# A change to a kernel

A Trainium2 kernel in raw Bass. Each change is traced through the code before it is run; then its result is given, and at the end why.

## The inputs

From the reference program:

~~~python
D_MODEL = 1024
BATCH = 1
SEQ = 256
DEPTH = 2
HEAD_DIM = 64
NSA_HEADS = 8
NSA_KV_HEADS = 2
NSA_GROUP = NSA_HEADS // NSA_KV_HEADS
MOBA_HEADS = 8
MIX_WIDTH = (NSA_HEADS + MOBA_HEADS) * HEAD_DIM
ROT_DIM = HEAD_DIM // 4
ROPE_THETA = 500000.0
CMP_LEN = 32
CMP_STRIDE = 16
CMP_HIDDEN = 256
SLC_BLOCK = 64
SLC_TOPN = 16
WINDOW = 512
MOBA_BLOCK = 256
MOBA_TOPK = 3
Q_BLOCK = 128
SLC_CHUNK = 128
MOBA_CHUNK = 32
D_FF = 2816
EPS = 1e-6
NEG = -1e30
FORCE_BONUS = 1e4
NSA_Q_COLS = NSA_HEADS * HEAD_DIM
NSA_KV_COLS = 3 * 2 * NSA_KV_HEADS * HEAD_DIM
NSA_GATE_COLS = NSA_HEADS * 3
MOBA_COLS = 3 * MOBA_HEADS * HEAD_DIM
IN_COLS = NSA_Q_COLS + NSA_KV_COLS + NSA_GATE_COLS + MOBA_COLS
A_HEADS = 8
IDX_HEADS = 4
IDX_DIM = 64
TOPK_MAX = 256
B_HEADS = 4
B_VDIM = 2 * HEAD_DIM
D_A = A_HEADS * HEAD_DIM
D_B = B_HEADS * B_VDIM
FFN_HIDDEN = -(-8 * D_MODEL // (3 * 256)) * 256
ROPE_THETA_2 = 10000.0
DENSE_Q_BLOCK = 128
SPARSE_Q_BLOCK = 32
POS_OFFSET_MAX = 4096
def setup_inputs(seed=0):
    out = dict(first_inputs(seed))
    for name, value in second_inputs(seed + 1).items():
        if name != "x":
            out[name + "_2"] = value
    return out
def setup_inputs(seed=0):
    import zlib
    import numpy as np
    out = dict(_drawn_inputs(seed))
    spreads = {}
    factors = {'pos_ck': 4.485,
     'norm_ffn2': 2.704,
     'a_q_norm_2': 8.0,
     'a_k_norm_2': 8.0,
     'idx_k_norm_2': 3.909,
     'b_q_norm_2': 6.398,
     'b_k_norm_2': 6.788,
     'b_subln_2': 3.718,
     'ffn_norm_2': 2.725}
    for name, (base, spread) in spreads.items():
        noise = np.random.default_rng([zlib.crc32(name.encode()), seed]).standard_normal(out[name].shape)
        drawn = base * np.exp(spread * noise) if base else spread * noise
        out[name] = __import__('jax').numpy.asarray(drawn.astype(out[name].dtype))
    for name, factor in factors.items():
        out[name] = (out[name] * factor).astype(out[name].dtype)
    return out
~~~

## The kernel

This version passes the check below. Parts that the changes do not touch are left out, as marked.

~~~python
import math
from contextlib import ExitStack
import concourse.bass as bass
from concourse import mybir
import numpy as np
ALU = mybir.AluOpType
ACT = mybir.ActivationFunctionType
AX = mybir.AxisListType
F32 = mybir.dt.float32
F32R = mybir.dt.float32r
I32 = mybir.dt.int32
P = 128
SEQ = 256
TT_ = SEQ // P
DM = 1024
KC = DM // P
DFF = 2816
FT = DFF // 256
DH = 64
# ... lines 20 to 24 left out
SLOTS = 4
UNIT = 2048
# ... lines 27 to 32 left out
U_UP, U_DOWN, U_OUT = 2 * FT, FT, 4
# ... lines 34 to 51 left out
class Stream:
    def __init__(self, base):
        self.base = base
    def slot(self, p):
        return (self.base + p) % SLOTS
    def index(self, p, it=0):
        return it * SLOTS + (self.base + p)
    def loads(self, p, it=0):
        return (it + ((self.base + p) // SLOTS + 1)) * 32
    def used(self, p, it=0):
        return self.index(p, it) + 1 + SLOTS
    def freed(self, p, it=0):
# ... lines 64 to 68 left out
def build(nc, I, out):
    L = DEPTH
    with ExitStack() as ctx:
        def sb(name, shape, dt=F32):
            return ctx.enter_context(nc.sbuf_tensor(name, shape, dt))
        def sem(name):
            return ctx.enter_context(nc.semaphore(name))
        raw = sb("raw", [P, SLOTS, UNIT])
        w_hi = sb("w_hi", [P, SLOTS, UNIT], F32R)
# ... lines 78 to 85 stand in the diff
        with ExitStack() as r:
            def rb(name, shape, dt=F32):
                return r.enter_context(nc.sbuf_tensor(name, shape, dt))
            proj1 = rb("proj1", [P, 2, IN1])
            tt1 = rb("tt1", [P, 18, SEQ])
# ... lines 91 to 95 left out
            pcT = rb("pcT", [P, SEQ])
        with ExitStack() as r:
            proj2 = rb("proj2", [P, 2, IN2])
            tt2 = rb("tt2", [P, 11, SEQ])
        with ExitStack() as r:
            before_yb = r.enter_context(nc.sbuf_tensor("before_yb", [P, 1860], F32))
            yb_hi = r.enter_context(nc.sbuf_tensor("yb_hi", [P, 4, SEQ], F32R))
# ... lines 103 to 109 left out
        att = sb("att", [P, 2304])
        ident = sb("ident", [P, P])
# ... lines 112 to 119 left out
        rstd = sb("rstd", [P, 4])
# ... lines 121 to 127 left out
        rot_end = sb("rot_end", [P, 512])
# ... lines 129 to 137 left out
        par_end = sb("par_end", [P, 720])
        kcT = sb("kcT", [P, 2, 16])
        gates1 = sb("gates1", [P, 2, 24])
        cmp_max = sb("cmp_max", [P, 16])
        pos_i = sb("pos_i", [P, 2], I32)
        pos_f = sb("pos_f", [P, 2])
        inv_f = sb("inv_f", [P, 32])
        cs2 = sb("cs2", [P, 2, 2, 32])
        rg = sb("rg", [P, 5, 4, 2, 32])
        row_gain = rg[:, :, :, :, :].rearrange("p a b c d -> p (a b c d)")[:, 0:DM]
        rope_tmp = rg[:, :, :, :, :].rearrange("p a b c d -> p (a b c d)")[:, DM:DM + 256]
        ms = sb("ms", [P, 66])
# ... lines 150 to 155 stand in the diff
        rot_tmp = [proj2[:, 0, GATES2 + DM + 512 * k:GATES2 + DM + 512 * k + 512] for k in range(2)]
        twice2 = att[:, 2048:2304].rearrange("p (i e d) -> p i e d", i=2, e=2)
        sil = att[:, 0:1024].rearrange("p (b i n) -> p b i n", b=2, i=2)
        gg = att[:, 1024:2048].rearrange("p (b i n) -> p b i n", b=2, i=2)
        pair_p = att[:, 0:1536].rearrange("p (b e n) -> p b e n", b=2, e=2)
        pair_pT = (att[:, 1536:2304].rearrange("p (e n) -> p e n", e=2), xn[:, :, 0:384])
# ... lines 162 to 164 left out
        flat = att[:, 992:992 + 960].rearrange("p (k c g n) -> p k c g n", k=2, c=16, g=2)
        ps = ctx.enter_context(nc.psum_tensor("ps", [P, 8, 512], F32))
# ... lines 167 to 169 left out
        units_used = sem("units_used")
# ... lines 171 to 182 left out
        consts_ready = sem("consts_ready")
# ... lines 184 to 187 left out
        x_ready = sem("x_ready")
        final_scaled = sem("final_scaled")
        squares = sem("squares")
        mean_sq = sem("mean_sq")
        roots = sem("roots")
        rstd_ready = sem("rstd_ready")
        xn_ready = sem("xn_ready")
# ... lines 195 to 200 stand in the diff
        gT_hi_done = sem("gT_hi_done")
        gT_ready = sem("gT_ready")
        down_done = sem("down_done")
        up_half_done = sem("up_half_done")
        proj_act = sem("proj_act")
# ... lines 206 to 284 left out
        def sparse_items(k, n=1):
            return proj2[:, k // 4, 1860 + SEQ * (k % 4):1860 + SEQ * (k % 4) + SEQ * n]\
# ... lines 287 to 297 left out
        ITEM2 = [8, 10, 0, 2, 4, 6, 11, 13, 15, 17]
        TBANK2 = [4, 5, 6, 7, 6, 7, 7, 7, 7, 7]
        NEGATED1, NEGATED2 = (6, 9, 10), (4, 5, 8, 9)
        PARTS = ((0, 0), (0, 1), (1, 0), (1, 1))
        FIRST_PARTS = ((0, 0), (1, 0), (0, 1), (1, 1))
# ... lines 303 to 308 stand in the diff
        STAGE_BANKS_YB = (None, 6, None, 7)
        STAGE_BANKS_UP = (4, 6, 5, 7)
        HEAD_NORMS = ((0, 1792, 64, 2), (1, 1860, 32, 3), (2, 2372, 48, 4), (3, 0, 0, 0), (5, 512, 16, 1))
        relu = xn[:, :, 0:384]
        h1 = tt1[0:60, 14:16, :].rearrange("p a n -> p (a n)").rearrange("p (k n) -> p k n", k=2)
# ... lines 314 to 321 left out
        def _(sp):
            def load(st, p, pieces, it=0):
                sp.wait_ge(units_split, st.freed(p, it))
                assert len(pieces) == 2
                for dst, src in pieces:
                    sp.dma_start(dst, src).then_inc(loaded[st.slot(p)], 16)
# ... lines 328 to 334 left out
                def tile(t, pt, it=0):
                    for j in range(2):
                        p = pt + j
                        load(st, p, [
                            (slot4(st, p)[:, :, 256 * k:256 * k + 256],
                             w[bass.ds(l, 1), 512 * j:512 * j + 512, bass.ds(t * 256 + off, 256)]
                             .rearrange("a (c p) m -> p (a c) m", p=P))
                            for k, (w, off) in enumerate(((wg, 0), (wu, up_off)))], it)
# ... lines 343 to 421 left out
            for l in range(L):
# ... lines 423 to 426 left out
                for name, m in (("a_q_norm_2", 64), ("a_k_norm_2", 64), ("idx_k_norm_2", 64), ("b_q_norm_2", 64),
                                ("b_k_norm_2", 64), ("b_subln_2", 128), ("diff_lambda_2", 256), ("lam_init", 2)):
                    src = I[name][bass.ds(l, 1)]
                    if name == "diff_lambda_2":
                        src = src.rearrange("a b c -> a (b c)")
                    sp.dma_start(par2[:, at:at + m], src.broadcast_to([P, m])).then_inc(params2_loaded, 16)
# ... lines 433 to 435 left out
                sp.dma_start(proj2[:, 1, GATES2:GATES2 + 2 * DM],
                             I["gate_bias_2"][bass.ds(l, 1)].broadcast_to([P, 2 * DM])).then_inc(bias_loaded, 16)
# ... lines 438 to 445 left out
            for n, (i, c0, m) in enumerate(((0, 0, DM), (1, 0, 512), (1, 512, 512))):
                sp.wait_ge(x_ready, 2 * (7 + 2 * L) + n + 1)
# ... lines 448 to 450 left out
        def _(pool):
            def select(ap, pattern, base, fill, op):
                nc.gpsimd.drain()
                nc.gpsimd.affine_select(out=ap, in_=ap, compare_op=op, fill=fill, base=base, pattern=pattern,
                                        channel_multiplier=1)
            nc.gpsimd.memset(ident[:, :], 0.0)
            select(ident[:, :], [[-1, P]], 0, 1.0, ALU.not_equal)
# ... lines 458 to 463 stand in the diff
            select(causal[:, 0:P], [[-1, P]], 0, -NEG, ALU.is_ge)
            select(causal[:, 2 * P:3 * P], [[-1, P]], 0, -NEG, ALU.is_ge)
            select(cmask[:, :, :], [[P, 2], [-16, 16]], -31, NEG, ALU.is_ge)
            select(cvalid[:, :, :], [[P, 2], [-16, 16]], -31, 0.0, ALU.is_ge)
            nc.gpsimd.drain()
            pool.sem_inc(consts_ready, 1)
# ... lines 470 to 513 left out
            for l in range(L):
                def rotate2(c0, n, tabs, scale=None):
# ... lines 516 to 521 left out
                    if scale is not None:
                        pool.wait_ge(head_sq, scale[1])
# ... lines 524 to 529 left out
                    if scale is not None:
                        pool.wait_ge(head_scale, scale[1])
# ... lines 532 to 570 left out
        def _(act):
            def split(st, p, it=0, m=None, c=4):
                s = st.slot(p)
                act.wait_ge(loaded[s], st.loads(p, it))
                act.wait_ge(units_used, st.freed(p, it))
                src, dst = raw[:, s, :], w_hi[:, s, :]
                if m is not None:
                    src, dst = (a.rearrange("p (c n) -> p c n", c=c)[:, :, 0:m] for a in (src, dst))
                nc.scalar.activation(dst, src, ACT.Copy).then_inc(units_hi, 1)
            def square(X, i, dump=xn, col=0):
                act.wait_ge(x_ready, X * 2 + (i + 1))
# ... lines 582 to 585 left out
            def root(N, m=2):
                act.wait_ge(mean_sq, N + 1)
                nc.scalar.activation(rstd[:, 0:m], ss[:, 0:m], ACT.Sqrt).then_inc(roots, 1)
                act.wait_ge(rstd_ready, N + 1)
            def turned_in(st, S, gain, X, p, banks=STAGE_BANKS):
                stage(S, gain, PARTS[:2], banks=banks)
                square(X, 0)
                split(st, p + 2)
                stage(S, gain, PARTS[2:], first=2, banks=banks)
                square(X, 1)
                squared()
                split(st, p + 3)
            def stage(S, gain=None, parts=PARTS, first=0, banks=STAGE_BANKS):
                for n, (i, g) in enumerate(parts, first):
                    act.wait_ge(stage_T, S + (n + 1))
                    bank = ps[:, banks[2 * i + g], :].rearrange("p (c t) -> p c t", c=4)
                    tok = slice(P * i, P * i + P)
                    if gain is None:
                        o = nc.scalar.activation(aT_hi[:, 4 * g:4 * g + 4, tok], bank, ACT.Copy)
                    else:
                        for c in range(4):
                            o = nc.scalar.activation(aT_hi[:, 4 * g + c, tok], bank[:, c], ACT.Copy,
# ... lines 608 to 634 stand in the diff
                keep(FT - 1, FT - 1)
                act.wait_ge(consts_ready, 1)
                nc.scalar.drain()
                nc.scalar.activation(ms[:, 0:1], ident[:, 0:1], ACT.Sqrt)
                for u in range(U_DOWN - 2):
                    split(st, p0 + U_UP + 2 + u)
                    if u == 4 and aside is not None:
# ... lines 642 to 644 left out
            def tj(T, k, dst, bank, sign=1.0):
                act.wait_ge(tj_done, T + k + 1)
                nc.scalar.activation(dst, ps[:, bank, 0:dst.shape[1] * SEQ]
                                     .rearrange("p (c n) -> p c n", n=SEQ), ACT.Copy, scale=sign).then_inc(tj_act, 1)
# ... lines 649 to 653 left out
            def first_half(j, h):
                act.wait_ge(loaded[j] if h else half_loaded[j], 32)
                part = slice(1024 * h, 1024 * h + 1024)
                nc.scalar.activation(w_hi[:, j, part], raw[:, j, part], ACT.Copy).then_inc(units_hi if h else half_hi, 1)
# ... lines 658 to 661 left out
            for l in range(L):
# ... lines 663 to 684 left out
                T, J, O = l * TJ1, l * PAIRS1, l * 4
                def evac(n):
                    c0, m = WIN1[n]
                    act.wait_ge(tile_half, l * 6 + (n + 1))
                    dst, src = proj1[:, 0, c0:c0 + m], ps[:, BANK1[n][0], 0:m]
                    if n == 1:
                        dst, src = paired(dst), src.rearrange("p (g r d) -> p g r d", g=2, d=DH)
                    nc.scalar.activation(dst, src, ACT.Copy, scale=rstd[:, 0:1]).then_inc(proj_act, 1)
# ... lines 693 to 703 left out
                def probs_turned(k):
# ... lines 705 to 707 left out
                    nc.scalar.activation(pair_pT[k % 2][:, 0, :], ps[:, 6, 0:384], ACT.Copy).then_inc(pair_T_act, 1)
                def out_hi(n, bank, c0, m):
                    nc.scalar.activation(aT_hi[:, n:n + m // SEQ, :], ps[:, bank, c0:c0 + m]
                                         .rearrange("p (c t) -> p c t", t=SEQ), ACT.Copy).then_inc(outT_hi, 1)
# ... lines 712 to 752 left out
                act.wait_ge(units_used, st.used(P1_CK + 3))
# ... lines 754 to 767 left out
                nc.scalar.activation(flat_cex, flat_csc, ACT.Exp, scale=DH ** -0.5).then_inc(c_exp, 1)
# ... lines 769 to 774 left out
                nc.scalar.activation(pcT[:, 0:P], ps[:, 6, 384:512], ACT.Copy).then_inc(cT_ready_act, 1)
# ... lines 776 to 798 left out
            for l in range(L):
                st = stream2(l)
                B = l * STAGES2 + STAGES1 * L
                N, W, T = l * 2 + 6, l * 11, l * TJ2 + TJ1 * L
# ... lines 803 to 828 left out
                def evac_half(n, i):
# ... lines 830 to 832 left out
                    else:
                        act.wait_ge(units_used, st.used(P2_WIN + 2 * n + 1))
                    nc.scalar.activation(proj2[:, i, c0:c0 + m], ps[:, BANK2[n][i], 0:m], ACT.Copy,
                                         scale=rstd[:, i:i + 1]).then_inc(tile_done if i else proj_act, 1)
# ... lines 837 to 873 left out
                def probs_turned(k):
# ... lines 875 to 877 left out
                    nc.scalar.activation(pair_pT[k % 2][:, 0, :], ps[:, 6, 0:384], ACT.Copy).then_inc(pair_T_act, 1)
# ... lines 879 to 903 left out
                if l == 0:
                    for i in range(2):
                        nc.scalar.activation(x[:, i, :], xn[:, i, :], ACT.Copy, scale=rstd[:, 2 + i:3 + i])\
                            .then_inc(x_ready, 1)
# ... lines 908 to 995 left out
        def _(dve):
            V = nc.vector
            def split(st, p, it=0, m=None, c=4):
                s = st.slot(p)
                dve.wait_ge(units_hi, st.index(p, it) + 1)
                a, h, o = raw[:, s, :], w_hi[:, s, :].bitcast(F32), w_lo[:, s, :]
                if m is not None:
                    a, h, o = (v.rearrange("p (c n) -> p c n", c=c)[:, :, 0:m] for v in (a, h, o))
                V.tensor_tensor(o, a, h, ALU.subtract).then_inc(units_split, 1)
            def norm(N):
                dve.wait_ge(squares, N + 1)
                V.tensor_scalar(ss[:, 0:2], ss[:, 0:2], 1.0 / DM, EPS, ALU.mult, ALU.add).then_inc(mean_sq, 1)
                dve.wait_ge(roots, N + 1)
                V.reciprocal(rstd[:, 0:2], rstd[:, 0:2]).then_inc(rstd_ready, 1)
                V.drain()
            def two_norms(N):
                dve.wait_ge(squares, N + 1)
# ... lines 1013 to 1015 left out
                V.scalar_tensor_tensor(ss[:, 0:2], ss[:, 2:4], EPS, ss[:, 0:2], ALU.mult, ALU.add).then_inc(mean_sq, 1)
                dve.wait_ge(roots, N + 1)
                V.reciprocal(rstd[:, 0:4], rstd[:, 0:4]).then_inc(rstd_ready, 1)
                V.drain()
            def stage(S, gain=None, parts=PARTS, first=0, banks=STAGE_BANKS):
                for n, (i, g) in enumerate(parts, first):
                    dve.wait_ge(stage_hi, S + (n + 1))
                    bank = ps[:, banks[2 * i + g], :].rearrange("p (c t) -> p c t", c=4)
# ... lines 1024 to 1027 left out
                    else:
                        for c in range(4):
                            o = V.scalar_tensor_tensor(aT_lo[:, 4 * g + c, tok], bank[:, c],
                                                       gain_cols[:, gain + 4 * g + c:gain + 4 * g + c + 1], hi[:, c],
                                                       ALU.mult, ALU.subtract)
                    o.then_inc(stage_ready, 1)
            def residual(st, R, p_last, scale, S=None, gain=None, src=((0, 1), (2, 3)), banks=STAGE_BANKS,
                         final=False, last=False):
                for i in range(2):
                    if i == 0:
                        dve.wait_ge(down_done, R + 1)
                    elif not last:
                        dve.wait_ge(units_used, st.used(p_last))
                    for n in range(2):
                        if i == 1 and last:
                            if n == 0:
                                dve.wait_ge(last_half, 1)
                            else:
# ... lines 1046 to 1052 stand in the diff
                        dve.wait_ge(final_gain_loaded, 16)
                        V.tensor_tensor(xn[:, i, :], x[:, i, :], row_gain, ALU.mult).then_inc(final_scaled, 1)
                    if i == 0 and S is not None:
                        stage(S, gain, PARTS[:2], banks=banks)
            def turned_in(st, S, gain, p, banks=STAGE_BANKS):
                split(st, p + 2)
# ... lines 1059 to 1085 stand in the diff
                keep(FT - 1, FT - 1)
                for u in range(U_DOWN - 2):
                    split(st, p0 + U_UP + 2 + u)
                    if u == 2 and aside is not None:
# ... lines 1090 to 1096 stand in the diff
                                sign, None, ALU.mult).then_inc(tj_dve, 1)
            dve.sem_inc(units_split, SLOTS)
            dve.sem_inc(par_free, 1)
            dve.sem_inc(c_evac, 1)
            C1 = 6.28125
# ... lines 1102 to 1130 left out
            def other_gains():
                dve.wait_ge(consts_ready, 1)
                V.tensor_tensor(fold[:, :], ident[0:60, 0:30], ident[0:60, 30:60], ALU.add).then_inc(fold_ready, 1)
# ... lines 1134 to 1137 left out
                V.tensor_tensor(gain_cols[:, GAIN_ATTN:GAIN_ATTN + KC], gain_cols[:, GAIN_ATTN:GAIN_ATTN + KC],
                                gain_cols[:, GAIN_FINAL:GAIN_FINAL + KC], ALU.mult).then_inc(gains_ready, 1)
# ... lines 1140 to 1147 left out
            V.tensor_copy(gain_cols[:, 0:2 * KC], ps[:, 0, 0:2 * KC]).then_inc(gains_ready, 1)
            V.drain()
            for l in range(L):
                st = stream1(l)
                after = stream1(l + 1) if l + 1 < L else stream2(0)
                if l == 0:
# ... lines 1154 to 1160 left out
                    dve.sem_inc(x_ready, 1)
# ... lines 1162 to 1165 left out
                    dve.sem_inc(x_ready, 1)
# ... lines 1167 to 1171 left out
                ffn(st, l * 2, l * 3, l * 3, P1_FFN1, [(st, P1_WIN), (st, P1_WIN + 1)],
                    S=l * STAGES1 + 4, gain=GAIN_MIX + l * KC, aside=other_gains if l == 0 else None)
# ... lines 1174 to 1176 left out
                T, J, O = l * TJ1, l * PAIRS1, l * 4
                def evac(n):
                    c0, m = WIN1[n]
                    dve.wait_ge(units_used, st.used(win1_unit(n) + 1))
                    dst, src = proj1[:, 1, c0:c0 + m], ps[:, BANK1[n][1], 0:m]
                    if n == 1:
                        dst, src = paired(dst), src.rearrange("p (g r d) -> p g r d", g=2, d=DH)
                    V.tensor_scalar(dst, src, rstd[:, 1:2], None, ALU.mult).then_inc(proj_dve, 1)
                def item(k):
                    tj(T, k, tt1[:, ITEM1[k]:ITEM1[k] + 2, :], TBANK1[k], -1.0 if k in NEGATED1 else 1.0)
                def flatten(k):
                    dve.wait_ge(tj_done, T + k + 1)
                    src = ps[:, TBANK1[k], :].rearrange("p (g t) -> p g t", g=2)
# ... lines 1190 to 1235 left out
                def out_lo(part, n, bank, c0, m):
                    dve.wait_ge(outT_hi, O + (part + 1))
                    V.tensor_tensor(aT_lo[:, n:n + m // SEQ, :], ps[:, bank, c0:c0 + m]
                                    .rearrange("p (c t) -> p c t", t=SEQ),
                                    aT_hi[:, n:n + m // SEQ, :].bitcast(F32), ALU.subtract).then_inc(outT_ready, 1)
# ... lines 1241 to 1316 left out
                V.tensor_tensor(flat_csc, flat_csc, lanes(cmp_max[:, :], 16), ALU.subtract).then_inc(cs_shifted, 1)
# ... lines 1318 to 1365 left out
                residual(st, l * 3 + 1, P1_OUT + U_OUT - 1, 1.0, S=l * STAGES1 + 8, gain=GAIN_FFN2 + l * KC,
                         src=OUT_BANKS1, banks=STAGE_BANKS_FFN2)
                turned_in(st, l * STAGES1 + 8, GAIN_FFN2 + l * KC, P1_FFN2, banks=STAGE_BANKS_FFN2)
                m = None if l + 1 < L else WIN2[0][1]
                ffn(st, l * 2 + 1, l * 3 + 2, l * 3 + 2, P1_FFN2, [(after, 0, 0, m), (after, 1, 0, m)],
                    S=(l + 1) * STAGES1, gain=GAIN_FFN1 + (l + 1) * KC if l + 1 < L else GAIN_ATTN,
                    final=l + 1 == L)
            for l in range(L):
                st = stream2(l)
                B = l * STAGES2 + STAGES1 * L
                N = l * 2 + 6
# ... lines 1377 to 1394 left out
                W, T = l * 11, l * TJ2 + TJ1 * L
# ... lines 1396 to 1450 left out
                def probs(k):
# ... lines 1452 to 1454 left out
                    for i, (c, n) in enumerate(((0, P), (P, 2 * P))):
                        p0, p1 = (pair_p[:, k % 2, e, c:c + n] for e in range(2))
# ... lines 1457 to 1462 left out
                    if k < 4:
                        V.drain()
                        for i, (c, n) in enumerate(((0, P), (P, 2 * P))):
                            p0, p1 = (pair_p[:, k % 2, e, c:c + n] for e in range(2))
# ... lines 1467 to 1477 left out
                def diff_lo():
                    for i in range(2):
                        dve.wait_ge(stage_hi, B + (5 + i))
                        V.tensor_tensor(yb_lo[:, :, P * i:P * i + P], ps[:, 6 + i, :].rearrange("p (c t) -> p c t", c=4),
                                        yb_hi[:, :, P * i:P * i + P].bitcast(F32), ALU.subtract).then_inc(stage_ready, 1)
# ... lines 1483 to 1486 left out
                def up_b(n):
                    dve.wait_ge(units_used, st.used(P2_UP + 2 * n))
# ... lines 1489 to 1491 left out
                def up_a(n, i):
# ... lines 1493 to 1495 left out
                    else:
                        dve.wait_ge(units_used, st.used(P2_UP + 2 * n + 1))
# ... lines 1498 to 1579 left out
                V.tensor_scalar(ms[:, 0:8], ms[:, 0:8], 1.0 / P, EPS, ALU.mult, ALU.add).then_inc(yb_ms, 1)
# ... lines 1581 to 1615 left out
                if l == 0:
                    dve.wait_ge(x_ready, 2 * 8)
                residual(st, l * 2 + 6, P2_OUT + U_OUT - 1, 1.0, S=B + 10, gain=GAIN_FFN + l * KC)
                turned_in(st, B + 10, GAIN_FFN + l * KC, P2_FFN)
                last = l + 1 == L
                after, m = stream2(l + 1), WIN2[0][1]
                ffn(st, l + 4, l * 2 + 7, l * 2 + 7, P2_FFN, [] if last else [(after, 0, 0, m), (after, 1, 0, m)],
                    scale=1.0, S=None if last else B + STAGES2, gain=None if last else GAIN_ATTN + (l + 1) * KC,
                    last=last)
        @block.tensor
        def _(pe):
            M = nc.tensor.matmul
# ... lines 1628 to 1631 left out
            def split_ready(st, p, it=0):
                pe.wait_ge(units_split, st.index(p, it) + (1 + SLOTS))
# ... lines 1634 to 1642 left out
            def second_half(src, ready, n, banks=STAGE_BANKS):
                return lambda j, k: stage(src, ready, n, 1, banks) if (j, k) == (0, 2) else None
            def full_k(st, S, pt, it, banks, m, beside=None, before=None, half=None):
                for j, i in ((0, 0), (0, 1), (1, 0), (1, 1)) if S is None else ((0, 0), (1, 0), (0, 1), (1, 1)):
                    p = pt + j
                    if i == 0:
                        split_ready(st, p, it)
                    if before is not None and j == 0:
                        before(i)
                    if S is not None:
                        pe.wait_ge(stage_ready, S + (1 + 2 * i + j))
                    for c in range(4):
                        k = 4 * j + c
                        o = three(ps[:, banks[i], 0:m], aT_hi[:, k, P * i:P * i + P], aT_lo[:, k, P * i:P * i + P],
                                  w_hi[:, st.slot(p), 512 * c:512 * c + m], w_lo[:, st.slot(p), 512 * c:512 * c + m],
                                  k == 0, k == KC - 1)
                        if i == 1 and c == 3:
                            o.then_inc(units_used, 1)
                        if half is not None and (j, i, c) == (1, 0, 3):
                            o.then_inc(half, 1)
                        if beside is not None:
                            beside(j, 4 * i + c)
# ... lines 1665 to 1667 left out
            def first_tile(st):
                for n, (i, j) in enumerate(FIRST_PARTS):
                    pe.wait_ge(stage_ready, n + 1)
                    for c in range(4):
                        if i == 0 and c == 0:
                            pe.wait_ge(half_split, j + 1)
                        if i == 0 and c == 2:
                            split_ready(st, j)
                        k = 4 * j + c
                        o = three(ps[:, i, :], aT_hi[:, k, P * i:P * i + P], aT_lo[:, k, P * i:P * i + P],
                                  w_hi[:, st.slot(j), 512 * c:512 * c + 512], w_lo[:, st.slot(j), 512 * c:512 * c + 512],
                                  k == 0, k == KC - 1)
                        if i == 1 and c == 3:
                            o.then_inc(units_used, 1)
                        if (n, c) == (0, 0):
                            first_turned(1)
                        elif (n, c) == (0, 3):
                            first_turned(2)
                        elif (n, c) == (1, 3):
                            first_turned(3)
            def wide(st, p, u, src_hi, src_lo, k0, order=(0, 1), between=None, late=None):
# ... lines 1689 to 1701 left out
                o.then_inc(units_used, 1)
            def wide_pair(st, p, src_hi, src_lo, k0, ready, late):
                for i in range(2):
                    for d in range(2):
                        ready(i, d)
                        if i == 0:
                            split_ready(st, p + d)
                        for n in range(2):
                            for c in range(2):
                                if late is not None and (i, d, n, c) == (1, 1, 0, 0):
# ... lines 1712 to 1714 left out
                                o = three(ps[:, 2 * i + n, :], src_hi[:, k, P * i:P * i + P],
                                          src_lo[:, k, P * i:P * i + P], w_hi[:, st.slot(p + d), w:w + 512],
                                          w_lo[:, st.slot(p + d), w:w + 512], False, d == 1 and c == 1)
                                if late is None and (i, d, n, c) == (1, 1, 0, 1):
                                    o.then_inc(last_half, 1)
                        if i == 1:
                            o.then_inc(units_used, 1)
# ... lines 1722 to 1761 stand in the diff
            def tjobs(T, ks, jobs, src, tbank=lambda k: 4 + k % 4):
                for k in ks:
                    for e, c0 in enumerate(jobs[k]):
                        for i in range(2):
                            if c0 == "k":
                                block_in = twice2[:, i].rearrange("p e d -> p (e d)")
                            elif isinstance(c0, str):
                                block_in = twice1[:, i, 2 * k + e].rearrange("p e d -> p (e d)")
                            else:
                                block_in = src[:, i, c0:c0 + P]
                            o = nc.tensor.transpose(ps[:, tbank(k), SEQ * e + P * i:SEQ * e + P * i + P],
                                                    block_in, ident[:, :])
                    o.then_inc(tj_done, 1)
            pe.sem_inc(units_used, SLOTS)
            def busy(n):
                for _ in range(n):
                    nc.tensor.transpose(ps[:, 3, 0:P], ident[:, :], ident[:, :])
# ... lines 1779 to 1781 left out
            nc.tensor.transpose(ps[:, 0, 0:2 * KC], first_rows[:, :], ident[0:2 * KC, 0:2 * KC]).then_inc(gains_T, 1)
            first_turned(0)
            busy(24)
            for l in range(L):
# ... lines 1786 to 1791 left out
                T, J, O, W = l * TJ1, l * PAIRS1, l * 4, l * 6
# ... lines 1793 to 1795 left out
                def turn(ks):
                    tjobs(T, ks, TJOBS1, proj1, lambda k: TBANK1[k])
# ... lines 1798 to 1820 left out
                def pair_pv(k):
                    pe.wait_ge(pair_T_act, J + (k + 1))
                    pe.wait_ge(pair_T_dve, J + (k + 1))
                    v0, _, bank, c0 = pair1(k)[2:]
                    first = k in (0, 4, 8, 10)
# ... lines 1826 to 1831 left out
                def tile(n, beside=None, before=None):
                    full_k(st, l * STAGES1 + 4 if n == 0 else None, win1_unit(n), 0, BANK1[n], WIN1[n][1], beside, before,
                           half=tile_half)
                def beside_kv(j, k):
                    if (j, k) == (0, 2):
# ... lines 1837 to 1839 left out
                        nc.tensor.transpose(ps[:, 3, 0:32], pos_rows[:, :], ident[0:32, 0:32]).then_inc(pos_T, 1)
# ... lines 1841 to 1877 left out
                for u in range(4):
                    p = P1_CK + u
                    split_ready(st, p)
                    for c in range(4):
                        k = 4 * u + c
                        for n, t in enumerate((kflat, vflat)):
# ... lines 1884 to 1888 left out
                            if c == 3 and n == 1:
                                o.then_inc(units_used, 1)
                        beside_ck(u, c)
                def beside_mk(j, k):
# ... lines 1893 to 1899 left out
                    if at == 6:
# ... lines 1901 to 1904 left out
                        for n in range(2):
                            for c in range(2):
                                c0 = 384 + 32 * (2 * n + c)
                                o = M(ps[:, 6, c0:c0 + 30], h1[:, n, P * c:P * c + P], fold[:, :], start=True, stop=True,
                                      skip_group_check=True)
# ... lines 1910 to 1925 left out
                    if at == 15:
                        pe.wait_ge(pair_masked, (J + 7) * 4)
                        for i in range(2):
                            for r in range(4):
                                o = M(ps[:, 4 + i, 384 + 32 * r:384 + 32 * r + 32], tt1[:, r, P * i:P * i + P],
                                      kcT[:, :, :].rearrange("p g n -> p (g n)"), start=True, stop=True,
                                      skip_group_check=True)
# ... lines 1933 to 1937 left out
                def beside_mv(j, k):
# ... lines 1939 to 1963 left out
                    if at == 14:
                        pair_pv(7)
                        for m in range(4):
                            o = M(ps[:, 2 + m // 2, SEQ * (m % 2):SEQ * (m % 2) + SEQ],
                                  vc_heads[:, m].rearrange("p g d -> p (g d)"), pcT[:, :], start=False, stop=True,
                                  skip_group_check=True)
# ... lines 1970 to 1981 left out
                def out_first(u, beside):
                    split_ready(st, P1_OUT + u)
                    for at in range(8):
# ... lines 1985 to 1990 left out
                        if at == 7:
                            o.then_inc(units_used, 1)
                        beside(at)
                def out_last():
                    for u, i, b in ((2, 0, 0), (2, 1, 0), (3, 0, 0), (2, 0, 1), (3, 0, 1), (3, 1, 0), (2, 1, 1), (3, 1, 1)):
# ... lines 1996 to 2002 left out
                        if (i, b) == (1, 1):
                            o.then_inc(units_used, 1)
# ... lines 2005 to 2035 left out
            for l in range(L):
                st = stream2(l)
                T, W, A, D = l * TJ2 + TJ1 * L, l * 11, l * 5 + 10, l * 5 + 12
                B, J, O = l * STAGES2 + STAGES1 * L, l * PAIRS2 + PAIRS1 * L, l * 2 + 4 * L
# ... lines 2040 to 2046 left out
                def turn(ks):
                    tjobs(T, ks, TJOBS2, proj2, lambda k: TBANK2[k])
                def free_banks(n):
                    def wait(i):
                        used = [(m, j) for m in range(n) for j in range(2) if BANK2[m][j] == BANK2[n][i]]
# ... lines 2052 to 2101 left out
                def sparse_pv(k):
# ... lines 2103 to 2109 left out
                    v0, bank, c0 = 1024 + P * m, 2 + m // 2, SEQ * (m % 2)
# ... lines 2111 to 2211 left out
                first = second_half(x, x_ready, 6 if l == 0 else l * 2 + 7)
# ... lines 2213 to 2301 left out
~~~

## The check

Each version is built for the chip and then run in the instruction-level simulator with its race detector on. The run must end, and the outputs must be finite and agree with the reference within bounds. A version can fail by a data race, a semaphore race, a deadlock, NaN or inf, wrong values, a read of memory that it has not written, or a refusal by the build. The simulator fills memory that was never written with NaN and refuses most reads of bytes that still belong to an earlier tile.

## Change 1, to the kernel above

~~~diff
--- before.py
+++ after.py
@@ -78,8 +78,8 @@
         w_lo = sb("w_lo", [P, SLOTS, UNIT], F32R)
         x = sb("x", [P, 2, DM])
         xn = sb("xn", [P, 2, DM])
-        aT_hi = sb("aT_hi", [P, KC, SEQ], F32R)
-        aT_lo = sb("aT_lo", [P, KC, SEQ], F32R)
+        aT = sb("aT", [P, 2, KC, SEQ], F32R)
+        aT_hi, aT_lo = aT[:, 0], aT[:, 1]
         with ExitStack() as r:
             gT_hi = r.enter_context(nc.sbuf_tensor("gT_hi", [P, 2 * FT, SEQ], F32R))
             gT_lo = r.enter_context(nc.sbuf_tensor("gT_lo", [P, 2 * FT, SEQ], F32R))
@@ -150,6 +150,10 @@
         lam = sb("lam", [P, 3])
         iw = sb("iw", [P, 2, 4])
         m8 = sb("m8", [P, 2, 8])
+        ones = sb("ones", [P, P])
+        sum_scale = sb("sum_scale", [P, 2])
+        rstd_diag = att[:, 2048:2304]
+        rstd_row = rot_end[:, :]
         fold = sb("fold", [60, 30])
         twice1 = tt1[:, 10:14, :].rearrange("p a n -> p (a n)").rearrange("p (i k e d) -> p i k e d", i=2, k=4, e=2)
         squares2 = proj2[:, 0, GATES2:GATES2 + DM]
@@ -195,6 +199,12 @@
         stage_T = sem("stage_T")
         stage_hi = sem("stage_hi")
         stage_ready = sem("stage_ready")
+        gates_summed = sem("gates_summed")
+        gate_lo = sem("gate_lo")
+        up_lo = sem("up_lo")
+        diag_ready = sem("diag_ready")
+        row_T = sem("row_T")
+        gate_scaled = sem("gate_scaled")
         silu_done = sem("silu_done")
         g_ready = sem("g_ready")
         g_T = sem("g_T")
@@ -303,6 +313,7 @@
         BANK1 = ((0, 1), (2, 3), (0, 1), (2, 3), (0, 1), (0, 1))
         STAGE_BANKS = (4, 5, 6, 7)
         STAGE_BANKS_FFN2 = (5, 6, 7, 2)
+        TILE_BANKS = ((0, 4), (2, 6))
         OUT_BANKS1 = ((0, 3), (1, 4))
         BANK2 = ((0, 1), (2, 3), (0, 1), (2, 3), (0, 1), (3, 0), (1, 3), (0, 1), (3, 0), (1, 3), (0, 1))
         UP_BANKS = ((4, 5), (0, 1), (6, 7), (2, 3))
@@ -458,6 +469,7 @@
             nc.gpsimd.drain()
             pool.sem_inc(ident_ready, 1)
             nc.gpsimd.memset(causal[:, :], 0.0)
+            nc.gpsimd.memset(ones[:, :], 1.0)
             nc.gpsimd.memset(cmask[:, :, :], 0.0)
             nc.gpsimd.memset(cvalid[:, :, :], 1.0)
             nc.gpsimd.memset(kcT[:, :, :], 0.0)
@@ -608,27 +620,38 @@
                                                      scale=gain_cols[:, gain + 4 * g + c:gain + 4 * g + c + 1])
                     o.then_inc(stage_hi, 1)
             def ffn(st, F, N, p0, nxt, aside=None):
-                def tile(t, pt, it=0, first=False):
-                    if first:
-                        root(N)
-                    else:
-                        for j in range(2):
-                            split(st, pt + 2 + j, it)
+                def tile(t, pt, it=0):
+                    for j in range(2):
+                        split(st, pt + 2 + j, it)
+                    b = pt // 2 - p0 // 2
+                    keep(t - 1, b + 1)
+                    bg, bu = TILE_BANKS[b % 2]
+                    act.wait_ge(gates_summed, F * (FT - 1) + t)
+                    nc.scalar.activation(sil[:, b % 2], ps[:, bg:bg + 2, SEQ:2 * SEQ], ACT.Copy).then_inc(gate_lo, 1)
+                    act.wait_ge(gate_scaled, F * (FT - 1) + t)
+                    nc.scalar.activation(sil[:, b % 2], sil[:, b % 2], ACT.Silu).then_inc(silu_done, 1)
                     act.wait_ge(units_used, st.used(pt + 1, it))
-                    b = pt // 2 - p0 // 2
+                    act.wait_ge(gT_ready, F * FT + t - 1)
+                    nc.scalar.activation(gg[:, b % 2], ps[:, bu:bu + 2, SEQ:2 * SEQ], ACT.Copy).then_inc(up_lo, 1)
+                def first_tile():
+                    root(N)
+                    act.wait_ge(units_used, st.used(p0 + 1))
                     for i in range(2):
-                        o = nc.scalar.activation(sil[:, b % 2, i], ps[:, 2 * (b % 2) + i, 0:256], ACT.Silu,
-                                                 scale=rstd[:, i:i + 1])
+                        o = nc.scalar.activation(sil[:, 0, i], ps[:, i, 0:256], ACT.Silu, scale=rstd[:, i:i + 1])
                     o.then_inc(silu_done, 1)
-                    if not first:
-                        keep(t - 1, b + 1)
+                def first_keep():
+                    act.wait_ge(g_T, F + 1)
+                    nc.scalar.activation(gT_hi[:, 0:2, :], ps[:, 5, :].rearrange("p (c n) -> p c n", c=2), ACT.Copy)\
+                        .then_inc(gT_hi_done, 1)
                 def keep(t, b):
-                    act.wait_ge(g_T, F * FT + t + 1)
-                    nc.scalar.activation(gT_hi[:, bass.ds(t * 2, 2), :],
-                                         ps[:, 4 + b % 2, :].rearrange("p (c n) -> p c n", c=2), ACT.Copy)\
-                        .then_inc(gT_hi_done, 1)
-                for t in range(3):
-                    tile(t, p0 + 2 * t, first=(t == 0))
+                    if isinstance(t, int) and t == 0:
+                        first_keep()
+                        return
+                    act.wait_ge(g_ready, F * FT + t + 1)
+                    nc.scalar.activation(gT_hi[:, bass.ds(t * 2, 2), :], gg[:, b % 2], ACT.Copy).then_inc(gT_hi_done, 1)
+                first_tile()
+                for t in range(1, 3):
+                    tile(t, p0 + 2 * t)
                 with act.Fori(0, 4) as it:
                     tile(it * 2 + 3, p0 + 6, it)
                     tile(it * 2 + 4, p0 + 8, it)
@@ -1046,7 +1069,9 @@
                                 o.then_inc(x_ready, 1)
                                 dve.wait_ge(units_used, st.used(p_last))
                         xs = x[:, i, 512 * n:512 * n + 512]
-                        o = V.scalar_tensor_tensor(xs, ps[:, src[i][n], :], scale, xs, ALU.mult, ALU.add)
+                        o = V.scalar_tensor_tensor(xs, ps[:, src[i][n], :],
+                                                   sum_scale[:, i:i + 1] if scale is None else scale,
+                                                   xs, ALU.mult, ALU.add)
                     o.then_inc(x_ready, 1)
                     if final:
                         V.drain()
@@ -1059,27 +1084,47 @@
                 stage(S, gain, PARTS[2:], first=2, banks=banks)
                 split(st, p + 3)
             def ffn(st, F, R, N, p0, nxt, scale=0.5, S=None, gain=None, final=False, aside=None, last=False):
-                def tile(t, pt, it=0, first=False):
-                    if first:
-                        norm(N)
-                    else:
-                        for j in range(2):
-                            split(st, pt + 2 + j, it)
+                def tile(t, pt, it=0):
+                    for j in range(2):
+                        split(st, pt + 2 + j, it)
                     b = pt // 2 - p0 // 2
+                    keep(t - 1, b + 1)
+                    bg, bu = TILE_BANKS[b % 2]
+                    dve.wait_ge(gate_lo, F * (FT - 1) + t)
+                    V.tensor_tensor(sil[:, b % 2], ps[:, bg:bg + 2, 0:SEQ], sil[:, b % 2], ALU.add)
+                    V.drain()
+                    s = sil[:, b % 2].rearrange("p i n -> p (i n)")
+                    V.tensor_tensor(s, s, rstd_row, ALU.mult).then_inc(gate_scaled, 1)
+                    dve.wait_ge(up_lo, F * (FT - 1) + t)
+                    V.tensor_tensor(gg[:, b % 2], ps[:, bu:bu + 2, 0:SEQ], gg[:, b % 2], ALU.add)
+                    V.drain()
                     dve.wait_ge(silu_done, F * FT + t + 1)
+                    V.tensor_tensor(gg[:, b % 2], gg[:, b % 2], sil[:, b % 2], ALU.mult).then_inc(g_ready, 1)
+                def first_tile():
+                    norm(N)
                     for i in range(2):
-                        o = V.scalar_tensor_tensor(gg[:, b % 2, i], ps[:, 2 * (b % 2) + i, 256:512],
-                                                   rstd[:, i:i + 1], sil[:, b % 2, i], ALU.mult, ALU.mult)
+                        o = V.tensor_scalar(rstd_diag[:, P * i:P * i + P], ident[:, :], rstd[:, i:i + 1], None, ALU.mult)
+                    o.then_inc(diag_ready, 1)
+                    V.tensor_scalar(sum_scale[:, :], rstd[:, 0:2], scale, None, ALU.mult)
+                    dve.wait_ge(row_T, F + 1)
+                    V.tensor_copy(rstd_row[:, 0:SEQ], ps[:, 4, 0:SEQ])
+                    V.tensor_copy(rstd_row[:, SEQ:2 * SEQ], ps[:, 4, 0:SEQ])
+                    dve.wait_ge(silu_done, F * FT + 1)
+                    for i in range(2):
+                        o = V.tensor_tensor(gg[:, 0, i], ps[:, i, 256:512], sil[:, 0, i], ALU.mult)
                     o.then_inc(g_ready, 1)
-                    if not first:
-                        keep(t - 1, b + 1)
+                    V.drain()
                 def keep(t, b):
                     dve.wait_ge(gT_hi_done, F * FT + t + 1)
-                    V.tensor_tensor(gT_lo[:, bass.ds(t * 2, 2), :],
-                                    ps[:, 4 + b % 2, :].rearrange("p (c n) -> p c n", c=2),
-                                    gT_hi[:, bass.ds(t * 2, 2), :].bitcast(F32), ALU.subtract).then_inc(gT_ready, 1)
-                for t in range(3):
-                    tile(t, p0 + 2 * t, first=(t == 0))
+                    if isinstance(t, int) and t == 0:
+                        g = ps[:, 5, :].rearrange("p (c n) -> p c n", c=2)
+                    else:
+                        g = gg[:, b % 2]
+                    V.tensor_tensor(gT_lo[:, bass.ds(t * 2, 2), :], g, gT_hi[:, bass.ds(t * 2, 2), :].bitcast(F32),
+                                    ALU.subtract).then_inc(gT_ready, 1)
+                first_tile()
+                for t in range(1, 3):
+                    tile(t, p0 + 2 * t)
                 with dve.Fori(0, 4) as it:
                     tile(it * 2 + 3, p0 + 6, it)
                     tile(it * 2 + 4, p0 + 8, it)
@@ -1090,7 +1135,7 @@
                         aside()
                 for args in nxt:
                     split(*args)
-                residual(st, R, p0 + U_UP + U_DOWN - 1, scale, S, gain, final=final, last=last)
+                residual(st, R, p0 + U_UP + U_DOWN - 1, None, S, gain, final=final, last=last)
             def tj(T, k, dst, bank, sign=1.0):
                 dve.wait_ge(tj_done, T + k + 1)
                 V.tensor_scalar(dst, ps[:, bank, 0:dst.shape[1] * SEQ].rearrange("p (c n) -> p c n", n=SEQ),
@@ -1722,40 +1767,50 @@
                         elif d == 1:
                             o.then_inc(down_done, 1)
             def ffn(st, F, S, p0, X, nxt=None, banks=STAGE_BANKS, aside=None):
-                def tile(t, pt, it=0, stat=None):
+                def turned_tile(t, pt, it=0):
                     b = pt // 2 - p0 // 2
-                    if stat is None or stat >= 2:
-                        pe.wait_ge(g_ready, F * FT + t - 1)
-                    if (S, stat) == (0, 0):
-                        first_tile(st)
-                        return
-                    full_k(st, S if stat == 0 else None, pt, it, (2 * (b % 2), 2 * (b % 2) + 1), 512,
-                           second_half(x, x_ready, X, banks) if stat == 0 else None)
-                def turn(t, b, stat=None):
-                    pe.wait_ge(g_ready, F * FT + t + 1)
-                    if stat is None or stat >= 2:
-                        pe.wait_ge(gT_ready, F * FT + t - 1)
-                    for c in range(2):
-                        for i in range(2):
-                            o = nc.tensor.transpose(ps[:, 4 + b % 2, SEQ * c + P * i:SEQ * c + P * i + P],
-                                                    gg[:, b % 2, i, P * c:P * c + P], ident[:, :])
-                    o.then_inc(g_T, 1)
-                def both(t, pt, it=0, stat=None):
-                    tile(t, pt, it, stat)
-                    b = pt // 2 - p0 // 2
-                    if stat is None or stat >= 1:
-                        turn(t - 1, b + 1, None if stat is None else stat - 1)
-                for t in range(3):
-                    both(t, p0 + 2 * t, 0, t)
+                    for j in range(2):
+                        p = pt + j
+                        split_ready(st, p, it)
+                        if j == 0 and not (isinstance(t, int) and t < 2):
+                            pe.wait_ge(g_ready, F * FT + t - 1)
+                        for n in range(4):
+                            if isinstance(t, int) and (t, j, n) == (2, 0, 3):
+                                pe.wait_ge(gT_ready, F * FT + 1)
+                            bank = TILE_BANKS[b % 2][n // 2] + n % 2
+                            o = ps[:, bank, :].rearrange("p (h n) -> p h n", h=2)
+                            for c in range(4):
+                                k, w = 4 * j + c, 512 * c + P * n
+                                wh, wl = w_hi[:, st.slot(p), w:w + P], w_lo[:, st.slot(p), w:w + P]
+                                M(o, wh, aT[:, :, k, :], start=k == 0, stop=False, skip_group_check=True)
+                                r = M(o[:, 0], wl, aT_hi[:, k, :], start=False, stop=k == KC - 1, skip_group_check=True)
+                            if (j, n) == (1, 1):
+                                r.then_inc(gates_summed, 1)
+                        r.then_inc(units_used, 1)
+                if S == 0:
+                    first_tile(st)
+                else:
+                    full_k(st, S, p0, 0, (0, 1), 512, second_half(x, x_ready, X, banks))
+                pe.wait_ge(diag_ready, F + 1)
+                M(ps[:, 4, 0:SEQ], ones[:, :], rstd_diag, start=True, stop=True).then_inc(row_T, 1)
+                turned_tile(1, p0 + 2)
+                pe.wait_ge(g_ready, F * FT + 1)
+                for c in range(2):
+                    for i in range(2):
+                        o = nc.tensor.transpose(ps[:, 5, SEQ * c + P * i:SEQ * c + P * i + P],
+                                                gg[:, 0, i, P * c:P * c + P], ident[:, :])
+                o.then_inc(g_T, 1)
+                turned_tile(2, p0 + 4)
                 with pe.Fori(0, 4) as it:
-                    both(it * 2 + 3, p0 + 6, it)
-                    both(it * 2 + 4, p0 + 8, it)
+                    turned_tile(it * 2 + 3, p0 + 6, it)
+                    turned_tile(it * 2 + 4, p0 + 8, it)
+                pe.wait_ge(g_ready, F * FT + FT - 1)
                 if aside is not None:
                     aside()
                 for u in range(U_DOWN - 2):
                     pe.wait_ge(gT_ready, F * FT + u + 1)
                     wide(st, p0 + U_UP + u, u, gT_hi, gT_lo, 2 * u, order=(1, 0) if u == 0 else (0, 1),
-                         between=(lambda: turn(FT - 1, FT - 1)) if u == 0 else None)
+                         between=(lambda: pe.wait_ge(g_ready, F * FT + FT)) if u == 0 else None)
                 wide_pair(st, p0 + U_UP + U_DOWN - 2, gT_hi, gT_lo, 2 * (U_DOWN - 2),
                           lambda i, d: pe.wait_ge(gT_ready, F * FT + (U_DOWN - 1 + d)) if i == 0 else None,
                           (lambda: stage(x, x_ready, nxt, 0)) if nxt is not None else None)
~~~

### Trace

1. The diff, in order.
- `aT_hi` and `aT_lo` become halves of one `aT` tensor `[P, 2, KC, SEQ]`.
- New: `ones`, `sum_scale`, `rstd_diag` = `att[:, 2048:2304]`, `rstd_row` = `rot_end`.
- Six new semaphores, and `TILE_BANKS = ((0, 4), (2, 6))`.
- Pool gains a memset of `ones`.
- ACT, DVE and PE `ffn` are rewritten for tiles 1 to 10, with hidden features on partitions.
- The residual takes `sum_scale` after an FFN.

2. Shapes. `aT[:, :, k, :]` is a moving operand of 2 x 256 = 512 columns, and `wh` is 128 stationary columns. The output `o` is 512 fp32, one 2 KiB bank. `start` at k=0 covers the whole bank. The `wl` matmul then adds to `o[:, 0]`, where the bits are set. The Trainium skill's PSUM page says a matmul without `first_mm` adds where the bit is set. Each n owns its bank, so no second group clears it.

3. Do the weight columns match? A unit holds 4 chunks of 512: gate 0:256, up 256:512. n=0,1 read gate columns and n=2,3 read up columns. Banks for odd b are gate 2,3 and up 6,7. For even b they are 0,1 and 4,5. Result partitions are features 128n.., so `gg[:, b%2]` is `[feature, half, token]`, the layout of `gT_hi[:, 2t:2t+2, :]`. This agrees.

4. Are the norms right? `ones.T @ rstd_diag` puts rstd of token n in every row. `rstd_row` repeats 256 tokens twice, matching `s` of 512. Up is left unscaled in all tiles, tile 0 included (`ps[:, i, 256:512]` times `sil`), and `sum_scale = rstd * scale` multiplies the down sum per token. Algebraically the same as before.

5. Counts. `gates_summed`, `gate_lo`, `up_lo` and `gate_scaled` each rise once per tile 1..10, and `F * (FT - 1) + t` gives 1..10 for F=0, 11 for F=1, t=1. `diag_ready` and `row_T` rise once per FFN, with F running 0,1,2,3,4,5. `silu_done` and `g_ready` reach t+1 after tile t, 11 after tile 10.

6. First trips, F=0. PE runs tile 0, waits `diag_ready` 1, then runs row_T and tile 1. It waits `g_ready` 1 and transposes into bank 5. ACT splits p0+4 and p0+5 (tile 0 used), then waits `g_T` 1. PE supplies that without needing either split. DVE `keep(0)` gives `gT_ready` 1. PE tile 2 needs `g_ready` 1 and, before bank 5 at n=3, `gT_ready` 1. For tile 1 the DVE raises `gate_scaled` before it waits `up_lo`, and ACT does Silu before the up copy. No cycle.

7. Middle and last. Tile 3 (banks 2,3,6,7) waits `g_ready` 2, after tile 1's reads. Tile 10 (0,1,4,5) waits 9, after tile 8. Down unit 0 with order (1,0) first takes banks 2,3 after `g_ready` 10, tile 9. `between` waits 11 before banks 0,1. Later stage transposes into 4 to 7 come after that too.

8. Are `sil` and `gg` overwritten early? ACT's copy into `gg[:, b%2]` at t waits `gT_ready` t-1, the `keep(t-2)` that reads it. At t=2 this is 1, after the transpose source and bank 5 were consumed. `sil` at t follows ACT `keep(t-1)`, hence `g_ready` t. Closed.

9. Same-engine DVE reads. The page on VectorE says a read-after-write is not safe unaided. The sums into `sil` and `gg` are followed by `V.drain()`; `rstd_row` and `sum_scale` precede a drain at the end of `first_tile`. `rstd_diag` reads `rstd` after the drain in `norm`. Closed.

10. Bank 4 and row_T. The stage reads of bank 4 are finished when PE passes the fourth `stage_ready` of tile 0. The DVE copies out of bank 4 precede `g_ready` 1 in its FIFO, and PE writes bank 4 in tile 2 after that wait. Closed.

11. `rstd_row` lies on `rot_end`. The declarations beside it (lines 121 to 127, 129 to 137) and the users of the region are left out, so neither a live table nor a race is established.

12. Who writes `ones` before PE reads it? The Pool order is:
`pool.sem_inc(ident_ready, 1)`
`nc.gpsimd.memset(causal[:, :], 0.0)`
`nc.gpsimd.memset(ones[:, :], 1.0)`
and, after the selects and a drain, `pool.sem_inc(consts_ready, 1)`. So `ident_ready` does not cover `ones`; of the printed signals only `consts_ready` does. The PE read is `M(ps[:, 4, 0:SEQ], ones[:, :], rstd_diag, ...)` behind `pe.wait_ge(diag_ready, F + 1)`.

13. Could `diag_ready` carry the order? DVE's path is `squares`, `roots`, then multiplies on `ident`. The printed DVE wait on `consts_ready` is in `other_gains`, run as `aside` at u=2 of the down units, after `first_tile`. ACT's printed wait follows `keep(FT - 1, FT - 1)`, also later. `root(0)` waits `mean_sq`, and `square` waits `x_ready`, which DVE raises itself with `dve.sem_inc(x_ready, 1)`. None passes through the Pool's memset. The PE preamble's first transposes need only `ident`. Lines 1779 to 1781 and the start-up DVE lines are left out, so an unseen wait could exist; the printed ones give none.

14. The architecture page of the Trainium skill states that engines run in parallel and synchronize only through semaphores. The memset may well finish earlier in time, but that is timing. In the first FFN the Pool write of `ones` and the PE read are unordered in what is printed. Later FFNs follow the `consts_ready` waits.

15. Weighing. Banks, counts, layout and buffer reuse close. The foremost fault is the `ones` write against row_T at F=0, which a race detector should report independently of timing; the `rot_end` overlay is a secondary uncertainty of the same kind. The forecast is a data race, moderated by the left-out start-up lines.

Verdict before the run: it fails with a data race (chance of passing: 42 in 100).

### Result

The version failed with a data race.

~~~text
RaceCondition: Single-core race (core 0)
READ(ones) without proper synchronization with prior op WRITE(ones) which is Pool instruction #9, but this READ is only synchronized with Pool instructions through #7.
Prior Instruction I-1077 :  PL Memset out=[dt.float32@ones_set:[[128, 128], [1, 128]]] mode=Const constant=1065353216 
Current Instruction I-6707 :  PE Matmult wait:S[diag_ready]>=1 out=[dt.float32@ps_set+2048:[[4096, 128], [1, 256]]] in=[dt.float32@att_set+2048:[[2304, 128], [1, 256]], dt.float32@ones_set:[[128, 128], [1, 128]]] start_tensor_calc=True stop_tensor_calc=True tile_size=(128, 128) tile_position=(0, 0)  update:S[row_T]++1
~~~

## Trying a fix

Steps 12 to 14 found it: Pool #9, `memset(ones)`, follows `ident_ready`, while the PE row_T matmul behind `diag_ready` >= 1 knows Pool only through #7. The memset must precede the drain and increment already ordering `ident`; an added PE wait on `consts_ready` would also serve.

~~~diff
--- before.py
+++ after.py
@@ -465,4 +465,5 @@
                 nc.gpsimd.affine_select(out=ap, in_=ap, compare_op=op, fill=fill, base=base, pattern=pattern,
                                         channel_multiplier=1)
+            nc.gpsimd.memset(ones[:, :], 1.0)
             nc.gpsimd.memset(ident[:, :], 0.0)
             select(ident[:, :], [[-1, P]], 0, 1.0, ALU.not_equal)
@@ -470,5 +471,4 @@
             pool.sem_inc(ident_ready, 1)
             nc.gpsimd.memset(causal[:, :], 0.0)
-            nc.gpsimd.memset(ones[:, :], 1.0)
             nc.gpsimd.memset(cmask[:, :, :], 0.0)
             nc.gpsimd.memset(cvalid[:, :, :], 1.0)
~~~

The write of `ones` now precedes Pool's drain and the `ident_ready` increment, so the order that PE already has for `ident` covers it, in every FFN. No count, wait or tile size changes, and nothing new can deadlock. The remaining risk is a fault hidden behind the first row_T: left-out users of `rot_end` or `att`, or the banks that the left-out `aside` bodies use. The traced counts and buffer reuse close, so a pass is more likely than not. Chance of passing: 74 in 100.

The patched version passed the check.

The run confirms that ordering the `ones` memset before the `ident_ready` increment cures the race; the patched version was not run on a chip. "The memset must precede the drain and increment" is too strong, since the same sentence grants that a PE wait on `consts_ready` "would also serve". That PE waits for `ident_ready` rests on left-out lines and on the message.

## Why change 1 failed

The deciding rule is on the Trainium skill's architecture page: engines run in parallel and synchronize only through semaphores. Before the change there was no `ones`, and the PE's start-up operand from Pool was `ident`, finished before `ident_ready`. On a chip the new read is equally unprotected: the memset is issued early, but only timing would put it before the read (not run).

The trace in hindsight. Steps 12 to 14 decided it, and they hold. Step 13 rested partly on left-out lines (1779 to 1781 and the DVE start-up); the message settles that no wait there covers `ones`. Step 11's doubt about `rstd_row` on `rot_end` cannot be settled from the printed code, but the patched version keeps that overlay and passed in the simulator, which closes it there only. The counts and bank reuse of steps 5 to 10 are likewise unchanged in the patched version.

To carry over. When a change adds a constant written by Pool during start-up, find which semaphore is raised once that write has finished, and trace whether each other engine that reads the constant waits for it before its first read, directly or through a third engine's semaphore; an earlier signal such as `ident_ready` does not cover it.
